# A change to a kernel

A Trainium2 kernel in raw Bass. Each change is traced through the code before it is run; then its result is given, and at the end why.

## The inputs

From the reference program:

~~~python
D_MODEL = 1024
BATCH = 1
SEQ = 1024
DEPTH = 2
N_META = 16
D_MIX = 1024
FOURIER_HEADS = 4
FOURIER_HEAD_DIM = 64
D_FOURIER = FOURIER_HEADS * FOURIER_HEAD_DIM
POOL_WINDOWS = (2, 4, 8, 16)
N_POOL_GROUPS = 4
POOL_GROUP_DIM = 64
D_POOL = N_POOL_GROUPS * POOL_GROUP_DIM
MLA_HEADS = 4
QK_NOPE_DIM = 128
QK_ROPE_DIM = 64
V_HEAD_DIM = 128
D_ATTN = MLA_HEADS * V_HEAD_DIM
Q_LORA_RANK = 384
KV_LORA_RANK = 256
ROPE_THETA = 10000.0
QUERY_BLOCK = 128
NORM_EPS = 1e-6
IN_SIZES = (D_FOURIER, D_FOURIER, D_POOL, D_POOL, Q_LORA_RANK, KV_LORA_RANK, QK_ROPE_DIM, D_ATTN)
D_IN = 2 * D_FOURIER + 2 * D_POOL + Q_LORA_RANK + KV_LORA_RANK + QK_ROPE_DIM + D_ATTN
DEPTH_2 = 1
PLE_DIM = 256
N_BRANCHES = 4
BRANCH_WIDTH = D_MODEL // 4
HEAD_DIM = 64
N_HEADS = BRANCH_WIDTH // HEAD_DIM
S5_GROUP_CH = 16
S5_GROUPS = BRANCH_WIDTH // S5_GROUP_CH
S5_STATE = 64
RWKV_DECAY_LORA = 64
RWKV_AAA_LORA = 64
RWKV_GATE_LORA = 128
D_FF = 4 * D_MODEL
QBLOCK = 128
LN_EPS = 1e-5
def setup_inputs(seed=0):
    out = dict(first_inputs(seed))
    for name, value in second_inputs(seed + 1).items():
        if name != "x":
            out[name + "_2"] = value
    return out
def setup_inputs(seed=0):
    import zlib
    import numpy as np
    out = dict(_drawn_inputs(seed))
    spreads = {}
    factors = {'q_norm_w': 3.501, 'kv_norm_w': 2.747}
    for name, (base, spread) in spreads.items():
        noise = np.random.default_rng([zlib.crc32(name.encode()), seed]).standard_normal(out[name].shape)
        drawn = base * np.exp(spread * noise) if base else spread * noise
        out[name] = __import__('jax').numpy.asarray(drawn.astype(out[name].dtype))
    for name, factor in factors.items():
        out[name] = (out[name] * factor).astype(out[name].dtype)
    return out
~~~

## The kernel

This version passes the check below. Parts that the changes do not touch are left out, as marked.

~~~python
from contextlib import ExitStack, contextmanager
from functools import partial
import math
import numpy as np
import concourse.bass as bass
from concourse import mybir
F32 = mybir.dt.float32
I32 = mybir.dt.int32
FR = mybir.dt.float32r
ACT = mybir.ActivationFunctionType
ALU = mybir.AluOpType
AX = mybir.AxisListType.X
P = 128
# ... lines 14 to 34 left out
F_IN, P_IN, CKV, CQ, KR, F_GATE, P_GATE, A_GATE = 0, 2, 4, 6, 9, 10, 12, 14
# ... lines 36 to 42 left out
        self.psum = ctx.enter_context(nc.psum_tensor("psum", [P, 8, 512], F32))
# ... lines 44 to 101 left out
        rows, m, cols = key
# ... lines 103 to 107 left out
        self.rows, self.last = rows, last
# ... lines 109 to 113 left out
        self.core, self.tiles, self.taken = core, tiles, 0
# ... lines 115 to 143 left out
    def product(self, g, k, acc, hi, lo, nch, ch, kt=KT):
        nc = self.core.nc
        for part, (w, x) in enumerate(((self.hi, hi), (self.hi, lo), (self.lo, hi))):
# ... lines 147 to 150 left out
def gemm(core, n, hi, lo, nch, ch, evac, src, rows, total, sq, coming, ahead, taken, heads):
# ... lines 152 to 155 left out
    with core.phase("x_hi", "x_lo", "squared", "totalled", "next_in") as \
            (block, x_hi, x_lo, squared, totalled, next_in):
        part = FirstTile(core, g0, acc[g0 % 2], hi, lo, nch, ch, src, x_hi, x_lo)
# ... lines 159 to 165 left out
        def _(sp):
            for dst, source in coming:
                sp.dma_start(dst, source).then_inc(next_in, 16)
# ... lines 169 to 212 left out
class FirstTile:
    def __init__(self, core, g, acc, hi, lo, nch, ch, src, x_hi, x_lo):
        self.core, self.g, self.acc, self.hi, self.lo, self.nch, self.ch = core, g, acc, hi, lo, nch, ch
        self.src, self.x_hi, self.x_lo = src, x_hi, x_lo
        self.done = 0
# ... lines 218 to 232 left out
    def scalar(self, act, pieces):
        for n in pieces:
            k, cols = self.pieces[n]
            self.core.nc.scalar.activation(self.hi(k)[:, cols], self.src(k)[:, cols], ACT.Copy).then_inc(self.x_hi, 1)
# ... lines 237 to 242 left out
class ScaledProducts:
    AHEAD = 4
    def __init__(self, core, n, hi, lo, src, scale, nch, ch, r, r_cols, rows, sq, follows):
        self.core, self.n, self.hi, self.lo, self.src, self.scale = core, n, hi, lo, src, scale
        self.nch, self.ch, self.r, self.r_cols = nch, ch, r, r_cols
        self.rows, self.sq = rows, sq
# ... lines 249 to 252 left out
    def begin(self, semaphores):
        (self.x_hi, self.x_lo, self.h_squared, self.h_totalled, self.sums_done, self.var_ready,
         self.r_ready) = semaphores
        self.g0 = self.core.weights.take(self.n)
        self.acc = [self.core.psum[:, 3 * b:3 * b + self.nch, 0:self.ch] for b in range(2)]
    def sync(self, sp, up_to=None, first=0):
# ... lines 259 to 287 left out
    def scalar_start(self, act, ready):
        for k in range(KT):
            ready(act, k)
            self.core.nc.scalar.activation(self.hi(k), self.src(k), ACT.Copy, scale=self.scale(k)).then_inc(self.x_hi, 1)
# ... lines 292 to 300 left out
        self.core.nc.vector.scalar_tensor_tensor(out=self.lo(k), in0=self.src(k), scalar=self.scale(k),
                                                 in1=self.hi(k).bitcast(F32), op0=ALU.mult, op1=ALU.subtract) \
# ... lines 303 to 338 left out
    def vector_tile(self, dve, m, dst, scale=1.0):
# ... lines 340 to 351 left out
def input_products(core, io, slots, more, hi, lo, h, vecs, r, tmp, ones, coming, comes_first, follows):
# ... lines 353 to 358 left out
    with core.phase(*x.SEMAPHORES, "squared", "totalled", "csums_done", "cvar_ready", "cr_ready", "c_normed",
                    "next_in", "row_step", "counts_in0", "counts_in1") as (block, *sems):
        squared, totalled, csums_done, cvar_ready, cr_ready, c_normed, next_in, row_step = sems[len(x.SEMAPHORES):-2]
        rows = InputRows(core, core.nc.vector, slots, more, row_step, sems[-2:])
        ready = comes_first(x, *sems[:len(x.SEMAPHORES)])
        @block.sync
        def _(sp):
            if x.g0:
                sp.wait_ge(core.weights.tile_done, x.g0)
            for dst, source in coming:
                sp.dma_start(dst, source).then_inc(next_in, 16)
# ... lines 370 to 483 left out
class PairedProducts:
# ... lines 485 to 492 left out
        self.core, self.io, self.hi, self.lo, self.w = core, io, hi, lo, core.weights
# ... lines 494 to 501 left out
        self.slots, self.before, last = [], [], {}
# ... lines 503 to 507 left out
    def begin(self, rows, scale, r, wait_plain, semaphores):
        self.rows, self.scale, self.r, self.wait_plain = rows, scale, r, wait_plain
        (pw_in0, pw_in1, self.w_sums, self.w_hi_done, self.w_lo_done, self.scaled, self.t_sums, self.t_hi_done,
         self.t_lo_done, self.done, self.copied, self.step, *self.stored) = semaphores
# ... lines 512 to 535 left out
    def quarter_free(self, eng, p, i):
        u = 4 * p + i
        if u >= 6:
            eng.wait_ge(self.stored[u % 6], 16 * (u // 6))
# ... lines 540 to 545 left out
    def store(self, sp, p, i, step):
# ... lines 547 to 549 left out
        sp.dma_start(self.io["proj2"][m][:, cols], self.quarter(p, i)).then_inc(self.stored[(4 * p + i) % 6], 16)
    def all_stored(self, eng):
        uses = 4 * self.n
        for n in range(6):
            eng.wait_ge(self.stored[n], 16 * ((uses - n + 5) // 6))
# ... lines 555 to 565 left out
    def scalar_weight(self, act, x):
# ... lines 567 to 571 left out
        if self.before[x] is not None:
            act.wait_ge(self.done, self.before[x] + 1)
        self.core.nc.scalar.activation(self.ring(self.w.hi, x), self.source(x), ACT.Copy).then_inc(self.w_hi_done, 1)
    def scalar_copy(self, act, p):
        act.wait_ge(self.done, 7 * p + 1)
# ... lines 577 to 586 left out
    def tensor_pair(self, pe, p):
        nc = self.core.nc
        for j in range(7):
# ... lines 590 to 597 left out
            dst = self.core.psum[:, self.bank(p, j), :]
# ... lines 599 to 608 left out
            last.then_inc(self.done, 1)
# ... lines 610 to 644 left out
    def vector_add(self, dve, p, j, dst, src):
        dve.wait_ge(self.done, 7 * p + j + 1)
# ... lines 647 to 652 left out
        self.core.nc.vector.scalar_tensor_tensor(out=self.quarter(p, i), in0=self.quarter(p, i), scalar=scale, in1=self.r[:, cols],
                                                 op0=ALU.mult, op1=ALU.mult).then_inc(self.step, 1)
    def vector_first(self, dve, p):
        before = self.STEPS * p
# ... lines 657 to 666 left out
        before = self.STEPS * p
# ... lines 668 to 679 left out
def branch_products(core, io, hi, lo, stage, sq, h_all, vecs, r, ones, pairs, s5, coming, comes_first):
# ... lines 681 to 687 left out
    with core.phase(*x.SEMAPHORES, "stored0", "stored1", "h_normed", "h_stored", "next_in", *PairedProducts.SEMAPHORES,
# ... lines 689 to 694 left out
        stored = [stored0, stored1]
# ... lines 696 to 700 left out
        def _(sp):
            sp.wait_ge(w.tile_done, g0)
            for dst, source in coming:
                sp.dma_start(dst, source).then_inc(next_in, 16)
# ... lines 705 to 729 left out
        def _(pool):
# ... lines 731 to 734 left out
            pool.wait_ge(pairs.done, max(n for n in range(7 * pairs.n)
# ... lines 736 to 744 left out
        def _(act):
            def store(m):
                x.wait_read_out(act, m)
                act.dma_start(io["proj2"][PLAIN2[m]], stage[:, m % 2, :]).then_inc(stored[m % 2], 16)
# ... lines 749 to 766 left out
            for b in range(2):
                act.wait_ge(stored[b], 16 * ((plain + 1 - b) // 2))
# ... lines 769 to 774 left out
            act.wait_ge(pairs.done, 7 * (pairs.n - 1) + pairs.S3 + 1)
# ... lines 776 to 778 left out
        def _(dve):
            def tile(m):
                if m >= 2:
                    dve.wait_ge(stored[m % 2], 16 * (m // 2))
# ... lines 783 to 838 left out
class BranchesEnded:
    def __init__(self, pairs, stored_rows, h_stored):
        self.pairs, self.stored_rows, self.h_stored = pairs, stored_rows, h_stored
    def stored(self, eng):
        for b in range(2):
            eng.wait_ge(self.stored_rows[b], 16 * ((len(PLAIN2) + 1 - b) // 2))
        self.pairs.all_stored(eng)
    def h_kept(self, eng):
        eng.wait_ge(self.h_stored, 16 * KT)
    def multiplied(self, eng):
        eng.wait_ge(self.pairs.done, 7 * self.pairs.n)
    def read_out(self, eng):
        eng.wait_ge(self.pairs.step, self.pairs.STEPS * self.pairs.n)
class GateTiles:
    def __init__(self, core, io, hi, lo, r, stage):
        self.core, self.io, self.hi, self.lo, self.r, self.stage = core, io, hi, lo, r, stage
# ... lines 855 to 858 left out
        self.stored = [core.sem("gate_stored0"), core.sem("gate_stored1")]
# ... lines 860 to 883 left out
    def vector(self, dve):
# ... lines 885 to 891 left out
        if x >= 2:
            dve.wait_ge(self.stored[c], 16 * t)
# ... lines 894 to 897 left out
    def sync(self, sp, tiles):
        w = self.core.weights
        for t in range(self.half_stored // 2, self.half_stored // 2 + tiles):
# ... lines 901 to 903 left out
            sp.dma_start(self.io["gates_kept"][t, :, 0:CH2], self.stage[:, 0, :]).then_inc(self.stored[0], 16)
            sp.wait_ge(w.acc_free[g % 2], g // 2 + 1)
            sp.dma_start(self.io["gates_kept"][t, :, CH2:], self.stage[:, 1, :]).then_inc(self.stored[1], 16)
# ... lines 907 to 911 left out
def load_rows(core, io, h, ident, ones, vecs, x, *semaphores):
    w = core.weights
    x.begin(semaphores)
# ... lines 915 to 936 left out
def output_product(core, h, mix, heads, hi, lo, sq, r, coming, x, *semaphores):
# ... lines 938 to 940 left out
    return gemm(core, KT, hi, lo, NC1, CH1, residual, lambda k: mix[:, k, :], lambda m: h[:, m, :], r,
                lambda b: sq[:, b, :], [coming], x.vector_ahead, lambda: x.begin(semaphores), heads=heads)
# ... lines 943 to 982 left out
def fourier_and_pool(core, io, layer, slots, mix, rope, vecs, tensors):
# ... lines 984 to 993 left out
    with core.phase("z_done", "z_saved", *[f"tab{t}" for t in range(NQ)], "time_done", "even_saved", "spectrum_ready",
# ... lines 995 to 1042 left out
        def _(act):
            for t in range(NQ):
                act.wait_ge(z_done, t + 1)
                nc.scalar.activation(z[:, t].rearrange("p j a n -> p (j a n)"), core.psum[0:QT, t % 2, :],
                                     ACT.Copy).then_inc(z_saved, 1)
# ... lines 1048 to 1051 left out
            for j in range(2):
                act.wait_ge(time_done, j + 1)
                even = evens[:, j, :]
                for half in range(2):
                    nc.scalar.activation(even[:, half * HA:half * HA + widths[half]],
                                         core.psum[:, 4 * j + half, 0:widths[half]],
                                         ACT.Copy).then_inc(even_saved, 1)
# ... lines 1059 to 1093 left out
class InputRows:
    PAD = 8
    def __init__(self, core, dve, slots, more, row_step, counts_in):
        self.core, self.dve, self.slots, self.row_step, self.counts_in = core, dve, slots, row_step, counts_in
# ... lines 1098 to 1102 left out
        self.done = 0
    def step(self, ins):
        self.done += 1
        ins.then_inc(self.row_step, 1)
        self.dve.wait_ge(self.row_step, self.done)
# ... lines 1108 to 1131 left out
        for rows, win in ((slice(0, 64), b), (slice(64, P), a)):
# ... lines 1133 to 1156 left out
def latent_heads(core, io, layer, slots, mix, rope, wqk, ident, tensors, first_tile):
# ... lines 1158 to 1181 left out
    with core.phase("pads_set", "wqk_in2", "wqk_in3", "job_done", "job_hi", "job_saved", "qr_step",
# ... lines 1183 to 1194 left out
        def _(pe):
# ... lines 1196 to 1216 left out
            def work(job):
# ... lines 1218 to 1236 left out
                else:
                    k0, src, kt = (3, CKV, 2) if kind == "kn" else (0, CQ, 3)
# ... lines 1239 to 1264 left out
        def _(act):
            for s in steps:
# ... lines 1267 to 1273 left out
                for job in head_jobs(s):
# ... lines 1275 to 1278 left out
                    if kind == "qr":
                        act.wait_ge(qr_ready, ropes[j] + 1)
                        nc.scalar.activation(qr_both[0:64, slot_of(n, c), :], qa[:], ACT.Copy).then_inc(job_hi, 1)
                    if kind == "qn":
                        nc.scalar.activation(qn_hi[:, slot_of(n, c), :], bank(j), ACT.Copy).then_inc(job_hi, 1)
                    if kind == "kn":
                        nc.scalar.activation(kn_hi[n % 2][:, chunk(c)], bank(j), ACT.Copy).then_inc(job_hi, 1)
                    if kind == "v":
                        nc.scalar.activation(v_hi[:, v_tiles(c), :], v_bank(j, c), ACT.Copy).then_inc(job_hi, 1)
# ... lines 1288 to 1298 left out
                if 1 <= s <= tiles:
# ... lines 1300 to 1303 left out
                    nc.scalar.activation(pT_hi[:, :, x % 3 * HT:(x % 3 + 1) * HT].rearrange("p (b t) n -> p b t n", b=3),
                                         turned, ACT.Copy).then_inc(turned_hi, 1)
# ... lines 1306 to 1406 left out
        rows = slice(64 * (g % 2), 64 * (g % 2) + 64)
# ... lines 1408 to 1431 left out
SC = 8
NCH = T2 // SC
S5_G = 16
S5_CH = 16
SHIFTS = 7
KSPAD = NCH // 2
def chain(eng, sem):
    done = [0]
    def link(ins):
        done[0] += 1
        ins.then_inc(sem, 1)
        eng.wait_ge(sem, done[0])
# ... lines 1444 to 1446 left out
def second_block(core, io, h_all, h_life, ones, ident, final_w, r, comes_first):
    nc = core.nc
    with core.scope():
        vecs = core.sb("vecs2", [P, int(V_END)])
        right = ExitStack()
        with core.scope():
# ... lines 1453 to 1457 left out
            with core.scope():
                stage, last_sq = core.sb("stage", [P, 2, T2]), core.sb("last_square", [P, TP])
                ended = branch_products(core, io, hi, lo, stage, last_sq[:], h_all, final_w, r, ones, pairs, s5,
                                        [(vecs[:], io["vec2"])], comes_first)
            h_life.close()
            ybr = right.enter_context(nc.sbuf_tensor("branches", [P, KT, T2], F32, side="right"))
            masks_life = ExitStack()
            masks = masks_life.enter_context(nc.sbuf_tensor("masks", [P, N_MASKS, P], F32, side="right"))
# ... lines 1466 to 1475 left out
class GatedBranches:
    def __init__(self, core, io, gates, ybr, y_hi, y_lo, ring, tmp, rows, hi, lo, x_lo):
        self.core, self.io, self.gates, self.ybr, self.y_hi, self.y_lo = core, io, gates, ybr, y_hi, y_lo
        self.ring, self.tmp, self.rows, self.hi, self.lo, self.x_lo = ring, tmp, rows, hi, lo, x_lo
# ... lines 1480 to 1491 left out
    def make(self):
        core, nc, w, io = self.core, self.core.nc, self.core.weights, self.io
        ybr, y_hi, y_lo, ring, tmp, rows = self.ybr, self.y_hi, self.y_lo, self.ring, self.tmp, self.rows
        with core.phase("gate_in0", "gate_in1", "gate_in2", "gate_in3", "y_hi", "y_lo", "values_done", "opened",
# ... lines 1496 to 1500 left out
            def _(sp):
                for m in range(N_GATES):
                    for b in range(2):
                        sp.wait_ge(self.gates.stored[b], 16 * (m + 1))
# ... lines 1505 to 1531 left out
            def _(act):
                def split(k):
                    nc.scalar.activation(y_hi[:, k, :], ybr[:, k, :], ACT.Copy).then_inc(y_hi_done, 1)
                def high(j, n=3, cols=slice(0, T2)):
                    act.wait_ge(added, 3 * j + n)
                    nc.scalar.activation(self.hi(j)[:, cols], rows(j)[:, cols], ACT.Copy).then_inc(merged_hi, 1)
# ... lines 1538 to 1550 left out
            def _(dve):
# ... lines 1552 to 1559 left out
                for b in range(2):
                    dve.wait_ge(self.gates.stored[b], 16 * N_GATES)
# ... lines 1562 to 1597 left out
def attention_branches(core, io, gates, masks, vecs, ybr):
# ... lines 1599 to 1650 left out
    with core.phase("at_f_in", "at_qk_s0", "at_qk_s1", "at_qk_f0", "at_qk_f1", "at_v_s", "at_v_f", "at_s5_in",
# ... lines 1652 to 1776 left out
        def _(act):
            step = chain(act, abs_step)
            nc.scalar.preload_act_table_set("natural_log_exp_and_others")
            def save_values(kind, hd):
# ... lines 1781 to 1783 left out
                nc.scalar.activation(v[:, kind, hd % 2, :], core.psum[:, 4, :], ACT.Copy).then_inc(v_saved, 1)
# ... lines 1785 to 1789 left out
            for i in range(count + 2):
# ... lines 1791 to 1811 left out
                if i >= 2:
# ... lines 1813 to 1815 left out
                    nc.scalar.activation(probT[:].rearrange("p t n -> p (t n)")[:, 0:width(i - 2)],
                                         core.psum[:, 4:6, :].rearrange("p a n -> p (a n)")[:, 0:width(i - 2)],
                                         ACT.Copy).then_inc(probT_saved, 1)
# ... lines 1819 to 1872 left out
def rwkv_branch(core, io, gates, masks, vecs, ybr):
# ... lines 1874 to 1881 left out
    KKN, BETA, LD, LREL = 0, 2, 4, 6
    A_, G_, BONUS = 0, 2, 4
# ... lines 1884 to 1891 left out
    with core.phase("zeroed", "rw_diff", "rw_mix", "rw_act", "rw_prod", "rw_saved", "lora_in", "rw_kk", "rw_sq",
# ... lines 1893 to 1960 left out
        def _(act):
# ... lines 1962 to 1968 left out
            for n in range(6):
# ... lines 1970 to 1972 left out
                if kind == 0:
                    ins = nc.scalar.activation(halves(rt(LD + j)), acc, ACT.Sigmoid, bias=vecs[:, V_W0 + j:V_W0 + j + 1])
                elif kind == 1:
                    ins = nc.scalar.activation(halves(ext[:, A_ + j, :]), acc, ACT.Sigmoid,
                                               bias=vecs[:, V_A0 + j:V_A0 + j + 1])
                else:
                    ins = nc.scalar.activation(halves(ext[:, G_ + j, :]), acc, ACT.Copy)
                ins.then_inc(saved, 1)
                if kind == 0:
                    act.wait_ge(saved, n + 1)
                    nc.scalar.activation(rt(LD + j), rt(LD + j), ACT.Copy, scale=DECAY_SCALE).then_inc(decay_ready, 1)
# ... lines 1984 to 2134 left out
def rwkv_chunks(core, gates, masks, raw, xs, mids, state, ybr, rows_kept):
    nc = core.nc
    psum = core.psum
# ... lines 2138 to 2174 left out
    with core.phase("c_zeroed", "c_diff", "c_exp", "c_scaled", "c_padded", "c_T", "c_Tsaved", "c_gram", "c_gsaved",
# ... lines 2176 to 2181 left out
        def _(act):
# ... lines 2183 to 2195 left out
            for c in range(-1, count + 1):
                for n in range(1, LEVELS):
                    if 0 <= c < count:
                        for g in range(2):
                            act.wait_ge(y_done, 12 * c + 2 * n + g - 1)
                            nc.scalar.activation(XY[:, 2 * g:2 * g + 2, :].rearrange("p h n -> p (h n)"),
                                                 psum[:, g, 0:256], ACT.Copy).then_inc(y_saved, 1)
                    if c >= 1 and n == 1:
                        act.wait_ge(rhs_done, c)
                        nc.scalar.activation(rhs[:, 0, :], psum[:, 4, 0:256], ACT.Copy).then_inc(rhs_saved, 1)
# ... lines 2206 to 2218 left out
                    if c + 1 < count and n == 3:
                        act.wait_ge(T_done, 2 * c + 3)
                        nc.scalar.activation(tm[:, (c + 1) % 2, 0:2].rearrange("p a j n -> p (a j n)"), psum[:, 6, :],
                                             ACT.Copy).then_inc(T_saved, 1)
                    if c + 1 < count and n == 4:
                        act.wait_ge(T_done, 2 * c + 4)
                        nc.scalar.activation(tm[:, (c + 1) % 2, 2].rearrange("p j n -> p (j n)"), psum[:, 7, 0:256],
                                             ACT.Copy).then_inc(T_saved, 1)
        @block.vector
        def _(dve):
            link = chain(dve, dve_step)
            def scale(h, i):
                now, old = half(h), half(h, 4)
                ins = None
                if i == 0:
                    dve.wait_ge(exp_done, 3 * h + 1)
                    ins = nc.vector.tensor_tensor(raw[:, 2:4, old], raw[:, 2:4, old], ybr[:, 4:6, now], ALU.mult)
                if i == 1:
                    ins = nc.vector.tensor_tensor(xs[:, 2:4, now], xs[:, 2:4, now], ybr[:, 4:6, now], ALU.mult)
                if i == 2:
                    dve.wait_ge(exp_done, 3 * h + 2)
                    ins = nc.vector.tensor_tensor(raw[:, 0:2, old], raw[:, 0:2, old], raw[:, 4:6, old], ALU.mult)
                if i == 3:
                    dve.wait_ge(exp_done, 3 * h + 3)
                    ins = nc.vector.tensor_tensor(xs[:, 0:2, now], xs[:, 0:2, now], raw[:, 6:8, old], ALU.mult)
                ins.then_inc(scaled_ready, 1)
# ... lines 2245 to 2291 left out
        def _(pool):
            def pad(c):
# ... lines 2294 to 2297 left out
                for i, src in ((0, b(c)), (1, k(c))):
                    dst = padded[:, i].rearrange("p (j e) n -> p j e n", e=2)
                    nc.gpsimd.tensor_copy(dst[0:64, :, 0, :], src[0:64]).then_inc(padded_ready, 1)
                    pool.wait_ge(padded_ready, 4 * c + 2 * i + 1)
                    nc.gpsimd.tensor_copy(dst[64:P, :, 1, :], src[64:P]).then_inc(padded_ready, 1)
# ... lines 2303 to 2316 left out
        def _(pe):
# ... lines 2318 to 2355 left out
            def end(c, step):
# ... lines 2357 to 2380 left out
                if step == 2:
                    pe.wait_ge(u_saved, c + 1)
                    pe.wait_ge(gram_saved, 5 * c + 5)
                    for j in range(2):
                        nc.tensor.matmul(psum[:, 4, j * P:(j + 1) * P], state[:, j, :], r(c)[:, j, :],
                                         start=True, stop=False)
                        for e in range(2):
                            hd = 2 * j + e
                            dst = psum[64 * e:64 * e + 64, 4, j * P:(j + 1) * P]
                            nc.tensor.matmul(dst, rhs[:, 1, hd * 64:(hd + 1) * 64], RBT[:, hd, :],
                                             start=False, stop=False)
                            last = nc.tensor.matmul(dst, time_major[:, 2, j, e * 64:(e + 1) * 64], RKT[:, hd, :],
# ... lines 2393 to 2440 left out
class S5Inputs:
    FIN_AT, SMALL_AT, LATE_AT, SHORT_AT = 44032, 52224, 57344, 192512
    def __init__(self, core, ident):
        self.core, self.ident = core, ident
        self.at = self.FIN_AT
        self.fin = self.home("s5_in", [P, 2, 8, P])
        assert self.at == self.SMALL_AT
        self.pw = self.home("s5_powers", [P, 2, SC + 1, 8])
        self.aw = self.home("s5_shift_powers", [P, 3, 7, 8])
        self.bb = self.home("s5_bbar", [P, 3, 8, S5_CH])
        self.at = self.SHORT_AT
        self.par = self.home("s5_par", [P, 3, 8])
        self.bc = self.home("s5_bc", [P, 4, 8, S5_CH])
        self.tmp = self.home("s5_tmp", [P, 16, 8])
        self.rnd = self.home("s5_round", [P, 8], I32)
        self.products = self.home("s5_products", [P, 2, 4 * 8])
        self.at = self.LATE_AT
        self.u = self.home("s5_u", [P, 2, T2])
        self.ug = self.home("s5_ug", [P, S5_G, NCH])
        self.kt = self.home("s5_scan_tmp", [P, 2, 2, T2])
        self.hout = self.home("s5_out", [P, 2, S5_G, (SC + 1) * S5_CH])
        self.glu = self.home("s5_glu", [P, 2, 2, P])
        self.scratch = core.place("s5_in_products", [P, 2, CH2], 188416)
    def home(self, name, shape, dt=F32):
        at = self.at
# ... lines 2466 to 2475 stand in the diff
    def load_rows(self, act, io):
        for m in range(2):
            act.dma_start(self.u[:, m, :], io["proj2"][P_S5 + m]).then_inc(self.u_in, 16)
            for i in range(SC):
                act.dma_start(self.ug[S5_CH * i:S5_CH * (i + 1), 8 * m:8 * m + 8, :],
                             io["proj2"][P_S5 + m].rearrange("(g c) (i n) -> i c g n", g=8, i=SC)[i]) \
                    .then_inc(self.u_in, 16)
    def wait_rows(self, eng):
        eng.wait_ge(self.u_in, 16 * 2 * (SC + 1))
    def scalar_clear(self, act):
        for e in range(2):
            rows = slice(64 * e, 64 * e + 64)
            for part in range(2):
                out = self.hout[rows, part].rearrange("p (t e) n -> p t e n", e=2)[:, :, 1 - e, :]
                self.core.nc.scalar.activation(out, self.ident[rows, 0:1].unsqueeze(2).broadcast_to(out.shape), ACT.Copy,
                                               scale=0.0).then_inc(self.out_cleared, 1)
    def scalar_step(self, act):
        act.wait_ge(self.par_in, 16)
        self.core.nc.scalar.activation(self.tmp[:, 0, :], self.par[:, 2, :], ACT.Exp).then_inc(self.exp_ready, 1)
    def scalar_angle(self, act):
# ... lines 2496 to 2502 left out
        self.link = link = chain(dve, self.stepped)
        def tt(o, a, b_, op):
            link(nc.vector.tensor_tensor(o, a, b_, op))
# ... lines 2506 to 2508 left out
        self.tt, self.ts = tt, ts
    def cmul(self, out_re, out_im, ar, ai, br, bi, p, q):
        tt = self.tt
# ... lines 2512 to 2519 left out
        nc, tt, ts, link, rnd = self.core.nc, self.tt, self.ts, self.link, self.rnd
# ... lines 2521 to 2529 left out
        for part in (6.28125, 0.0019350051879882812, 3.0199159819999247e-07):
# ... lines 2531 to 2534 left out
    def vector_coefficients(self, dve, part):
        nc, tt, ts, link, pw, bb, bc = self.core.nc, self.tt, self.ts, self.link, self.pw, self.bb, self.bc
        lre, lim = self.par[:, 0, :], self.par[:, 1, :]
        (_, mag, _, _, sn, sh, den, nr, fre, fim, t1, t2, _, rdn, _, _) = (self.tmp[:, i, :] for i in range(16))
        lbr, lbi = pw[:, 0, 1, :], pw[:, 1, 1, :]
# ... lines 2540 to 2560 left out
        def wide(ap):
            return ap.unsqueeze(2).broadcast_to([P, 8, S5_CH])
        if part == 2:
            dve.wait_ge(self.bc_in, 16)
            tt(bb[:, 0], wide(fre), bc[:, 0], ALU.mult)
            tt(bb[:, 2], wide(fim), bc[:, 1], ALU.mult)
            tt(bb[:, 0], bb[:, 0], bb[:, 2], ALU.subtract)
            tt(bb[:, 1], wide(fre), bc[:, 1], ALU.mult)
            tt(bb[:, 2], wide(fim), bc[:, 0], ALU.mult)
            tt(bb[:, 1], bb[:, 1], bb[:, 2], ALU.add)
    def vector_powers(self, dve, n):
        nc, link, pw = self.core.nc, self.link, self.pw
        if n == 1:
            link(nc.vector.memset(pw[:, 0, 0, :], 1.0))
            link(nc.vector.memset(pw[:, 1, 0, :], 0.0))
        some, last = slice(1, n + 1), [pw[:, q, n, :].unsqueeze(1).broadcast_to([P, n, 8]) for q in range(2)]
        s1, s2 = (self.products[:, q, 0:n * 8].rearrange("p (n t) -> p n t", t=8) for q in range(2))
        p = self.cmul(None, pw[:, 1, n + 1:2 * n + 1, :], pw[:, 0, some, :], pw[:, 1, some, :], last[0], last[1],
                      s1, s2)
        link(nc.vector.tensor_copy(pw[:, 0, n + 1:2 * n + 1, :], p))
    def vector_shift_powers(self, dve, which):
        nc, link, pw, aw = self.core.nc, self.link, self.pw, self.aw
        t1, t2 = self.tmp[:, 10, :], self.tmp[:, 11, :]
        if which[0] == 1:
            link(nc.vector.tensor_copy(aw[:, 0:2, 0, :], pw[:, :, SC, :]))
        for n in which:
            p = self.cmul(None, aw[:, 1, n, :], aw[:, 0, n - 1, :], aw[:, 1, n - 1, :], aw[:, 0, n - 1, :],
                          aw[:, 1, n - 1, :], t1, t2)
            link(nc.vector.tensor_copy(aw[:, 0, n, :], p))
        if which[-1] == 6:
# ... lines 2591 to 2599 stand in the diff
            return pw[:, q, n0:n1, :].rearrange("p n t -> p t n").unsqueeze(3).broadcast_to([P, 8, w, S5_CH])
        def coeff(i):
            return bc[:, i].unsqueeze(2).broadcast_to([P, 8, w, S5_CH])
        a, c2 = (kt[:, 0, q, 0:8 * w * S5_CH].rearrange("p (t x) -> p t x", t=8) for q in range(2))
        a4, c4 = (ap.rearrange("p t (n c) -> p t n c", n=w) for ap in (a, c2))
        tt(a4, powers(part), coeff(2), ALU.mult)
        tt(c4, powers(1 - part), coeff(3), ALU.mult)
# ... lines 2607 to 2621 stand in the diff
            t = slice(4 * half, 4 * half + 4)
            pr, pi = (pw[:, q, SC - 1::-1, t].rearrange("p i t -> p t i").unsqueeze(3).broadcast_to([P, 4, SC, S5_CH])
                      for q in range(2))
            br, bi = (bb[:, q, t].unsqueeze(2).broadcast_to([P, 4, SC, S5_CH]) for q in range(2))
            s1, s2, out = (ap.rearrange("p (t i c) -> p t i c", t=4, i=SC) for ap in (
                self.scratch[:, 0, :], self.scratch[:, 1, :], flat(fin[:, part, t])))
            tt(s1, pr, bi if part else br, ALU.mult)
            tt(s2, pi, br if part else bi, ALU.mult)
            tt(out, s1, s2, ALU.add if part else ALU.subtract)
def s5_branch(core, io, gates, masks, vecs, ybr, inputs, ended, ident, coming):
    nc = core.nc
    x = inputs
    u, kt, fin = x.u, x.kt, x.fin
    toe = core.sb("s5_toeplitz", [P, S5_G, P])
    glu = x.glu
    assert nc.sbuf_base <= x.FIN_AT
    finT = ybr[:, BR_S5:BR_S5 + 2, :].rearrange("p a (t n) -> p a t n", t=8)
    ks = [ybr[:, 2 + 3 * n:5 + 3 * n, :].rearrange("p a t -> p (a t)")
          .rearrange("p (q t n) -> p q t n", q=2, t=8) for n in range(2)]
    gates.two = True
    (g_saved, l_saved, dve_step, toe_in, rest_in) = s5_states(core, io, gates, ident, x, finT, toe, ks, ended,
                                                               [(glu[:], io["s5_glu_w"])] + coming)
    ug, hout = x.ug, x.hout
    final = ks[SHIFTS % 2]
    yg = fin.rearrange("p a t n -> p (a t) n")
    y = kt[:, 0]
    z = kt[:, 1]
    def by_chunk(row):
        return row.rearrange("p (i c) -> p c i", i=SC)
    with core.phase("yg_done", "yg_saved", "y_out0", "y_out1", "y_in0", "y_in1", "ys_saved", "gelu_ready", "glu_done", "glu_ready",
# ... lines 2652 to 2655 left out
        def _(sp):
# ... lines 2657 to 2659 left out
            for j in range(2):
                sp.wait_ge(y_out[j], 16)
                for g in range(8):
                    sp.dma_start(y[S5_CH * g:S5_CH * (g + 1), j, :].rearrange("c (i n) -> c i n", i=SC),
                                 io["s5_outputs"][j].rearrange("(i c) g n -> g c i n", i=SC)[g]).then_inc(y_in[j], 16)
# ... lines 2665 to 2674 left out
        def _(pe):
            pe.wait_ge(g_saved, 4)
            pe.wait_ge(l_saved, 4)
            pe.wait_ge(toe_in, 16 * SC)
            pe.wait_ge(dve_step, 2 * 16 * SHIFTS)
            for q in range(4):
                for g in range(4 * q, 4 * q + 4):
                    dst = core.psum[:, q, (g % 4) * P:(g % 4 + 1) * P]
                    nc.tensor.matmul(dst, toe[:, g, :], ug[:, g, :], start=True, stop=False)
                    for part in range(2):
                        last = nc.tensor.matmul(dst, hout[:, part, g, S5_CH:], final[:, part, g // 2, KSPAD - 1:KSPAD - 1 + NCH],
# ... lines 2686 to 2698 left out
        def _(act):
            for q in range(4):
                act.wait_ge(yg_done, q + 1)
                nc.scalar.activation(yg[:, 4 * q:4 * q + 4, :].rearrange("p g n -> p (g n)"), core.psum[:, q, :],
                                     ACT.Copy).then_inc(yg_saved, 1)
# ... lines 2704 to 2711 left out
        def _(dve):
# ... lines 2713 to 2718 left out
                gates.vector(dve)
            for m in range(2):
                dve.wait_ge(glu_ready, m + 1)
                nc.vector.tensor_tensor(ybr[:, BR_S5 + m, :].rearrange("p (c i) -> p c i", i=SC), by_chunk(z[:, m, :]),
                                        by_chunk(y[:, m, :]), ALU.mult).then_inc(s5_done, 1)
            for _half in range(3):
                gates.vector(dve)
def s5_states(core, io, gates, ident, x, finT, toe, ks, ended, coming):
    nc = core.nc
    fin, ug, bb, hout, kt, aw = x.fin, x.ug, x.bb, x.hout, x.kt, x.aw
    toe_row = kt.rearrange("p a b n -> p (a b n)")[0:S5_CH, 0:S5_G * P].rearrange("p (g n) -> p g n", g=S5_G)
    with core.phase("f_T", "f_Tsaved", "g_done", "g_saved", "toe_in", "l_done", "l_saved", "k_dve", "rest_in",
                    "cleared", "toe_cleared") as \
            (block, fT, fT_saved, g_done, g_saved, toe_in, l_done, l_saved, dve_step, rest_in, cleared, toe_cleared):
        def g_bank(q):
            return (4, 5, 0, 1)[q]
        @block.sync
        def _(sp):
            ended.stored(sp)
# ... lines 2738 to 2743 stand in the diff
            sp.wait_ge(g_saved, 4)
            for i in range(SC):
                sp.dma_start(toe[S5_CH * i:S5_CH * (i + 1), :, S5_CH * i:P],
                             toe_row[:, :, 0:P - S5_CH * i]).then_inc(toe_in, 16)
            gates.sync(sp, 9)
# ... lines 2749 to 2754 stand in the diff
            gates.tensor(pe, 2 * KT)
            ended.read_out(pe)
            for q in range(4):
                if q >= 2:
                    pe.wait_ge(fT_saved, q - 1)
                for n in range(4):
                    last = nc.tensor.transpose(core.psum[:, 2 + q % 2, n * P:(n + 1) * P],
                                               fin[:, q // 2, 4 * (q % 2) + n, :], ident[:])
                last.then_inc(fT, 1)
            x.wait_rows(pe)
            for part in range(2):
                pe.wait_ge(fT_saved, 2 * part + 2)
                for t in range(8):
                    for e in range(2):
                        last = nc.tensor.matmul(
                            core.psum[64 * e:64 * e + 64, 2 * part + t // 4, (t % 4) * P:(t % 4 + 1) * P],
                            finT[:, part, t, 64 * e:64 * e + 64], ug[:, 2 * t + e, :], start=True, stop=True)
# ... lines 2772 to 2777 stand in the diff
                for g in range(4 * q, 4 * q + 4):
                    dst = core.psum[0:S5_CH, g_bank(q), (g % 4) * P:(g % 4 + 1) * P]
                    nc.tensor.matmul(dst, bb[:, 0, g // 2, :], hout[:, 0, g, 0:P], start=True, stop=False)
                    last = nc.tensor.matmul(dst, bb[:, 1, g // 2, :], hout[:, 1, g, 0:P], start=False, stop=True)
                last.then_inc(g_done, 1)
# ... lines 2783 to 2798 stand in the diff
                    nc.scalar.activation(ks[0][:, part, :, KSPAD:].rearrange("p (a t) n -> p a t n", a=2)[:, a],
                                         core.psum[:, 2 * part + a, :].rearrange("p (t n) -> p t n", t=4), ACT.Copy) \
                        .then_inc(l_saved, 1)
            nc.scalar.activation(toe[:], ident[:, 0:1].unsqueeze(2).broadcast_to(toe.shape), ACT.Copy, scale=0.0) \
                .then_inc(toe_cleared, 1)
            for q in range(4):
                act.wait_ge(g_done, q + 1)
                nc.scalar.activation(toe_row[:, 4 * q:4 * q + 4, :].rearrange("p g n -> p (g n)"),
                                     core.psum[0:S5_CH, g_bank(q), :], ACT.Copy).then_inc(g_saved, 1)
        @block.vector
        def _(dve):
            done = [0]
            def shifted(dst, part, x, factor, add, t):
                if done[0] >= 16:
                    dve.wait_ge(dve_step, done[0] - 15)
                nc.vector.scalar_tensor_tensor(out=dst[:, part, t, KSPAD:], in0=x, scalar=factor[:, t:t + 1], in1=add,
                                               op0=ALU.mult, op1=ALU.add).then_inc(dve_step, 1)
                done[0] += 1
                if done[0] > 20 and done[0] % 12 == 8:
                    gates.vector(dve)
            x.vector_outs(dve)
            ended.stored(dve)
# ... lines 2821 to 2824 left out
            for n in range(SHIFTS):
                src, dst, d = ks[n % 2], ks[1 - n % 2], 1 << n
                back = slice(KSPAD - d, KSPAD + NCH - d)
                for part in range(2):
                    for t in range(8):
                        shifted(dst, part, src[:, 0, t, back], aw[:, part, n], src[:, part, t, KSPAD:], t)
                for part in range(2):
                    for t in range(8):
                        shifted(dst, part, src[:, 1, t, back], aw[:, 2 - 2 * part, n], dst[:, part, t, KSPAD:], t)
# ... lines 2834 to 2883 left out
def output_halves(core, io, block, branches, h_tiles, h_in, hi, lo, merged_lo, kept, norms, mlp):
# ... lines 2885 to 2887 left out
    with core.phase("other_done", "other_free", "swept", "swept_free") as (block, other_done, other_free, swept, swept_free):
# ... lines 2889 to 3003 left out
        def _(dve):
            def residual(half, m, out, done):
                norm = norms[half]
                if m < 2:
                    nc.vector.scalar_tensor_tensor(out=norm.x(m), in0=norm.x(m), scalar=float(ALPHA), in1=out,
                                                   op0=ALU.mult, op1=ALU.add).then_inc(done, 1)
                else:
                    nc.vector.tensor_tensor(norm.x(m), norm.x(m), out, ALU.add).then_inc(done, 1)
# ... lines 3012 to 3087 left out
class HalfNorm:
# ... lines 3089 to 3092 left out
    def __init__(self, core, half, tiles, rows, small, bank, g, b, out, ones, ident, semaphores):
        self.core, self.half, self.tiles, self.sm, self.bank = core, half, tiles, small, bank
        self.heads, self.rows, self.squares = rows
        self.g, self.b, self.out, self.ones, self.ident = g, b, out, ones, ident
        (self.early, self.c_summed, self.c_ready, self.shifted, self.late_shifted, self.squared, self.late, self.sq_added,
         self.summed, self.small, self.root, self.diag, self.spread, self.scaled, self.subtracted, self.ready, *rest) = semaphores
# ... lines 3099 to 3118 left out
    def shift_pair(self, dve, k, bank, done):
        dve.wait_ge(self.c_summed, 1)
        self.core.nc.vector.scalar_tensor_tensor(
            out=self.x(k, 2), in0=self.core.psum[:, bank:bank + 1, :].broadcast_to([P, 2, CH2]), scalar=-1.0 / (KT // 2 * P),
            in1=self.x(k, 2), op0=ALU.mult, op1=ALU.add).then_inc(done, 1)
# ... lines 3124 to 3180 left out
    def subtract(self, dve, k, scaled, n=2):
# ... lines 3182 to 3185 left out
    def copy_shift(self, act):
        act.wait_ge(self.spread, 2)
        self.core.nc.scalar.activation(self.row(self.SHIFT), self.psum(1), ACT.Copy).then_inc(self.copied, 1)
# ... lines 3189 to 3194 left out
        self.core.nc.scalar.activation(self.x(k), self.x(k), ACT.Identity, bias=self.b(k), scale=self.g(k)) \
            .then_inc(self.ready, 1)
    def store(self, sp, order):
        for n, k in enumerate(order):
            sp.wait_ge(self.ready, n + 1)
            cols = slice(self.half * CH2, (self.half + 1) * CH2)
            sp.dma_start(self.out[:, k, cols], self.tiles[:, k, cols]).then_inc(self.stored, 16)
class BlockMlp:
# ... lines 3203 to 3211 left out
    def __init__(self, core, io, x, x_hi, x_lo, hidden, total, r, values, firsts, norms, semaphores):
        self.core, self.io, self.x, self.x_hi, self.x_lo, self.hidden = core, io, x, x_hi, x_lo, hidden
        self.total, self.firsts, self.norms = total, firsts, norms
        self.pT, self.w_values = values
        (in0, in1, in2, self.w_summed, self.w_high, self.w_low, self.chunk_done, self.x_summed, self.x_high, self.x_low,
         self.kept, self.added, self.relued, self.hidden_21, self.hidden_done, self.tail_added, self.gate_open,
         self.values_in, self.values_done, self.gated) = semaphores
# ... lines 3219 to 3236 left out
        self.ended = {double[4]: e for e, double in enumerate(self.doubles) if double[4] is not None}
        act_ops = {0: (2, 1, 1, 0, 0, 0, 0), 1: (0,) * 7}
        dve_ops = {0: (0, 1, 1, 2, 1, 2, 1), 1: (2, 2, 2, 2, 1, 2, 1)}
        self.act_ops, self.dve_ops, self.banks, self.before, latest = [0], [0], [], [], {4: None, 0: None, 2: None}
# ... lines 3241 to 3332 left out
        return self.slot(self.core.weights.sums, j) if self.where(j)[2] in self.SUMS else self.raw[j % 3][:, 0:4]
# ... lines 3334 to 3361 left out
    def wait_term(self, eng, n, u, block):
# ... lines 3363 to 3365 left out
        if i >= 7:
            done = 2 * ((i - 7) % 2) + u + 1
            if block == (1, 0):
                eng.wait_ge(self.hidden_21, 4 * half + done)
            else:
                eng.wait_ge(self.hidden_done, 12 * half + {(0, 0): 0, (0, 1): 4, (1, 1): 8}[block] + done)
# ... lines 3372 to 3383 left out
    def part_sum(self, dve, n, u):
        q = self.product_of(n)
        if self.SIGNS[q]:
            for block in self.TERMS[q]:
                self.wait_term(dve, n, u, block)
            done = self.pieces(n) - 2 + u
            if done:
                dve.wait_ge(self.x_low, done)
# ... lines 3392 to 3427 left out
        w, psum = self.core.weights, self.core.psum
# ... lines 3429 to 3464 left out
        self.core.nc.scalar.activation(self.first_part(e, below, c), self.bank_pair(e), ACT.Copy, scale=scale) \
# ... lines 3466 to 3469 left out
        part = self.first_part(e, below, c)
# ... lines 3471 to 3473 left out
        part = self.total_part(e, below, c)
# ... lines 3475 to 3491 left out
    def make(self, block):
        nc, core, w = self.core.nc, self.core, self.core.weights
        before, after = self.firsts
# ... lines 3495 to 3499 left out
        def _(sp):
# ... lines 3501 to 3509 left out
            sp.wait_ge(zero.stored, 16 * KT)
            sp.wait_ge(one.stored, 16 * KT)
# ... lines 3512 to 3931 left out
        core = Core(nc, ctx)
# ... lines 3933 to 3942 left out
        core.weights = Weights(core, tiles)
# ... lines 3944 to 3968 left out
~~~

## The check

Each version is built for the chip and then run in the instruction-level simulator with its race detector on. The run must end, and the outputs must be finite and agree with the reference within bounds. A version can fail by a data race, a semaphore race, a deadlock, NaN or inf, wrong values, a read of memory that it has not written, or a refusal by the build. The simulator fills memory that was never written with NaN and refuses most reads of bytes that still belong to an earlier tile.

## Change 1, to the kernel above

~~~diff
--- before.py
+++ after.py
@@ -2466,10 +2466,10 @@
         self.at += -(-4 * math.prod(shape[1:]) // 64) * 64
         return self.core.place(name, shape, at, dt)
     SEMAPHORES = ("s5_dve", "s5_exp", "s5_ang", "s5_sin", "s5_par_in", "s5_bc_in", "s5_u_in",
-                  "s5_out_made", "s5_out_cleared")
+                  "s5_out_made", "s5_out_cleared", "s5_pool")
     def begin(self, semaphores):
         (self.stepped, self.exp_ready, self.ang_ready, self.sin_ready, self.par_in, self.bc_in,
-         self.u_in, self.out_made, self.out_cleared) = semaphores
+         self.u_in, self.out_made, self.out_cleared, self.pool_step) = semaphores
     def sync_parameters(self, sp, io):
         sp.dma_start(self.par[:], io["s5_par"]).then_inc(self.par_in, 16)
         sp.dma_start(self.bc[:], io["s5_bc"]).then_inc(self.bc_in, 16)
@@ -2591,9 +2591,33 @@
             link(nc.vector.tensor_scalar(aw[:, 2], aw[:, 1], -1.0, None, ALU.mult))
     def vector_outs(self, dve):
         for n0, n1 in ((0, SC), (SC, SC + 1)):
-            for part in range(2):
-                self.vector_out(dve, n0, n1, part)
-    def vector_out(self, dve, n0, n1, part):
+            self.vector_out(dve, n0, n1)
+    POOL_STEPS = 10
+    def gpsimd_outs(self, pool):
+        nc, pw, bc, hout = self.core.nc, self.pw, self.bc, self.hout
+        done = 0
+        for n0, n1 in ((0, SC), (SC, SC + 1)):
+            w = n1 - n0
+            a, c2 = (self.kt[:, 1, q, 0:8 * w * S5_CH].rearrange("p (t n c) -> p t n c", t=8, n=w) for q in range(2))
+            for q, out in ((1, a), (0, c2)):
+                power = pw[:, q, n0:n1, :].rearrange("p n t -> p t n").unsqueeze(3).broadcast_to([P, 8, w, S5_CH])
+                coeff = bc[:, 2 + (1 - q)].unsqueeze(2).broadcast_to([P, 8, w, S5_CH])
+                if done:
+                    pool.wait_ge(self.pool_step, done)
+                nc.gpsimd.tensor_tensor(out, power, coeff, ALU.mult).then_inc(self.pool_step, 1)
+                done += 1
+            pool.wait_ge(self.pool_step, done)
+            nc.gpsimd.tensor_tensor(a, a, c2, ALU.add).then_inc(self.pool_step, 1)
+            done += 1
+            pool.wait_ge(self.pool_step, done)
+            for e in range(2):
+                rows = slice(64 * e, 64 * e + 64)
+                dst = hout[rows, 1].rearrange("p (t e) n -> p t e n", e=2)[:, :, e, n0 * S5_CH:n1 * S5_CH]
+                nc.gpsimd.tensor_scalar(dst.rearrange("p t (n c) -> p t n c", n=w), a[rows], -1.0, None, ALU.mult) \
+                    .then_inc(self.pool_step, 1)
+                done += 1
+        pool.wait_ge(self.pool_step, self.POOL_STEPS)
+    def vector_out(self, dve, n0, n1, part=0):
         nc, tt, link, pw, bc, kt, hout = self.core.nc, self.tt, self.link, self.pw, self.bc, self.kt, self.hout
         w = n1 - n0
         def powers(q):
@@ -2607,15 +2631,11 @@
         for e in range(2):
             rows = slice(64 * e, 64 * e + 64)
             dst = hout[rows, part].rearrange("p (t e) n -> p t e n", e=2)[:, :, e, n0 * S5_CH:n1 * S5_CH]
-            if part == 0:
-                tt(dst, a[rows], c2[rows], ALU.subtract)
+            ins = nc.vector.tensor_tensor(dst, a[rows], c2[rows], ALU.subtract)
+            if n0 and e:
+                ins.then_inc(self.out_made, 1)
             else:
-                ins = nc.vector.scalar_tensor_tensor(out=dst, in0=a[rows], scalar=-1.0, in1=c2[rows],
-                                                     op0=ALU.mult, op1=ALU.subtract)
-                if n0 and e:
-                    ins.then_inc(self.out_made, 1)
-                else:
-                    link(ins)
+                link(ins)
     def vector_in(self, dve, part):
         tt, pw, bb, fin = self.tt, self.pw, self.bb, self.fin
         for half in range(2):
@@ -2738,6 +2758,7 @@
             ended.h_kept(sp)
             gates.sync(sp, 1)
             sp.wait_ge(x.out_made, 1)
+            sp.wait_ge(x.pool_step, x.POOL_STEPS)
             for dst, source in coming:
                 sp.dma_start(dst, source).then_inc(rest_in, 16)
             sp.wait_ge(toe_cleared, 1)
@@ -2749,6 +2770,7 @@
         @block.gpsimd
         def _(pool):
             ended.multiplied(pool)
+            x.gpsimd_outs(pool)
             gates.gpsimd(pool, 10)
         @block.tensor
         def _(pe):
@@ -2772,6 +2794,7 @@
                 last.then_inc(l_done, 1)
             pe.wait_ge(x.out_made, 1)
             pe.wait_ge(x.out_cleared, 4)
+            pe.wait_ge(x.pool_step, x.POOL_STEPS)
             for q in range(4):
                 if q == 2:
                     pe.wait_ge(l_saved, 2)
@@ -2783,16 +2806,16 @@
             gates.tensor(pe, 18 * KT)
         @block.scalar
         def _(act):
-            ended.stored(act)
             ended.h_kept(act)
+            for q in range(4):
+                act.wait_ge(fT, q + 1)
+                nc.scalar.activation(finT[:, q // 2, 4 * (q % 2):4 * (q % 2) + 4, :].rearrange("p t n -> p (t n)"),
+                                     core.psum[:, 2 + q % 2, :], ACT.Copy).then_inc(fT_saved, 1)
             for n in range(2):
                 pads = ks[n][:, :, :, 0:KSPAD].rearrange("p q t n -> p (q t) n")
                 nc.scalar.activation(pads, ident[:, 0:1].unsqueeze(2).broadcast_to(pads.shape), ACT.Copy, scale=0.0) \
                     .then_inc(cleared, 1)
-            for q in range(4):
-                act.wait_ge(fT, q + 1)
-                nc.scalar.activation(finT[:, q // 2, 4 * (q % 2):4 * (q % 2) + 4, :].rearrange("p t n -> p (t n)"),
-                                     core.psum[:, 2 + q % 2, :], ACT.Copy).then_inc(fT_saved, 1)
+            ended.stored(act)
             for part in range(2):
                 act.wait_ge(l_done, part + 1)
                 for a in range(2):
~~~

### Trace

1. Hunks in diff order.
   - `SEMAPHORES` and `begin` gain `s5_pool` / `pool_step` at the end.
   - `vector_outs` makes only part 0. The new `gpsimd_outs` makes part 1 on GpSimd, with scratch `kt[:, 1, q]` and output `hout[:, 1]`.
   - `vector_out` drops its part-1 arm and increments `out_made` on its last part-0 subtract.
   - `sync` waits for `pool_step` >= 10 before the `coming` DMAs.
   - `gpsimd` calls `gpsimd_outs` between `ended.multiplied` and `gates.gpsimd(pool, 10)`.
   - `tensor` waits for `pool_step` >= 10 before the `g_done` matmuls.
   - `scalar` writes `finT` first, then the `ks` pads, and waits `ended.stored` only after both.

2. Semaphore list. Nine names become ten, and `begin` unpacks ten targets in the same order, the new one last. The call that slices `sems` for S5 is left out. A slice by `len(SEMAPHORES)` carries the tenth along, as `input_products` does for its own class, but this one is not printed.

3. Arithmetic on GpSimd. The old part 1 was `powers(1)*coeff(2)` in `a`, `powers(0)*coeff(3)` in `c2`, then `a * -1 - c2`. The loop `((1, a), (0, c2))` gives q=1 with `bc[:, 2]` in `a`, and q=0 with `bc[:, 3]` in `c2`. It adds them and multiplies by -1.0, so the result is -(a + c2), the same value up to rounding. Columns are `n0*16:n1*16`: 0:128, then 128:144. Width 8\*8\*16 = 1024 fills one `kt[:, 1, q]` row if T2 is 1024, which `P * SC` suggests; the second round uses 128. Values agree.

4. Semaphore count on GpSimd.
   - Round one: op 1 has no wait, op 2 waits 1, the add waits 2, the two negations wait 3; total 5.
   - Round two: op 1 waits 5, so the negations that read `a` have ended before `a` is overwritten. Op 2 waits 6, the add waits 7, the negations wait 8; total 10.

   `POOL_STEPS = 10` matches, and the last wait holds the queue until all are done. GPSIMD cores are not ordered by consecutive instructions, according to the Trainium skill (GPSIMD Engine Reference), but here each dependent pair has a wait and partitions stay with their core anyway. Only GpSimd increments this semaphore in the printed code.

5. Operand rules. All operands are SBUF, so the ban on PSUM for GpSimd is not touched. Each pattern has a partition dim and three free dims, in the two products the same shapes the Vector engine took. The negations start at partitions 0 and 64 on both input and output. The scalar is an immediate. Legal as far as printed.

6. `vector_out` ending. For n0=0 both subtracts go through `link`. For n0=8, e=0 links and e=1 increments `out_made`. Exactly one increment reaches the waits for 1. The default `part=0` serves `powers(part)` and `powers(1 - part)`, so part 0 is unchanged.

7. Vector against GpSimd on the same bytes. Vector uses `kt[:, 0, q]` and `hout[:, 0]`; GpSimd uses `kt[:, 1, q]` and `hout[:, 1]`. `scalar_clear` writes slots `1 - e` of `hout`, GpSimd writes slots `e`. All disjoint. `toe_row` covers 16\*128 = 2048 elements, which is `kt[:, 0]` alone, and ACT writes it only after `g_done`, behind `out_made` and `pool_step`.

8. What lay under `kt[:, 1]` before? Homes from 57344: `u` 8192 bytes to 65536, `ug` 8192 to 73728, `kt` 16384 to 90112, `hout` 18432 to 108544. GpSimd's scratch is 81920 to 90112, and its output 99328 to 108544. Vector wrote on either side, in `kt[:, 0]` and `hout`, without `ended.stored`, so that neighbourhood looks like matmul operands rather than rows waiting for DMA. The 32768 bytes from `u` to the end of `kt` fit one 8-tile operand of width 1024. GpSimd first waits `pairs.done` for all `7 * n` matmul groups, which frees operands. Placement of `hi`, `lo` and the pair ring is left out; if a Vector read were the last use there, `multiplied` would not cover it. The evidence leans the other way.

9. Who orders GpSimd's reads of `pw` and `bc`? Vector makes `pw` in the earlier phase through `link`, which waits for each completion; it also waits `bc_in`. GpSimd itself waits neither `s5_dve` nor `bc_in`. If the phase ends with a meeting of all engines, Vector arrives with those writes complete, and GpSimd starts afterwards. The code of `core.phase` is left out. The printed tail waits in `ended` are for DMAs and for last, unlinked instructions. `vector_outs` runs in the new phase, where the powers must already be complete. Without that meeting the order would have to come through GpSimd's waits on other engines' work; it stays the main uncertainty.

10. Overwrite of `pw` and `bc` later. `coming` may land on the short-lived homes from 192512 (`masks` lies on the right side). `sync` now waits both `out_made` and `pool_step` 10, so GpSimd's reads end before those DMAs begin.

11. Scalar reorder. `finT` and the pads lie in `ybr`, on the right side, taken just after `h_life.close()`. `ended.h_kept` comes first and covers the DMAs that read `h_all`. Could the proj2 stores also read there? `h_all` is still being stored whole, so store slots inside it are unlikely; `stage` is a left-side tensor from `core.sb`. `toe`, which may reuse left space, is still written after `ended.stored`. `fT` follows `ended.read_out(pe)`, so Vector's pair steps are past as well.

12. Deadlock question. ACT waits `fT` before clearing the pads. PE raises `fT` after `gates.tensor(pe, 2 * KT)` and `read_out`; for q=2 it needs `fT_saved` 1, which ACT gives after q=0. PE's transposes need no pad. GpSimd waits only `pairs.done` and its own steps before `gates.gpsimd`, so it always reaches the gate work. `sync` does `gates.sync(sp, 1)` before the new wait, and GpSimd's outs need nothing from `sync`. If PE's first gate tile needs GpSimd, it is merely delayed. No cycle.

13. Matmul operands. PE reads `hout[:, 1]` only after `pool_step` 10, `out_cleared` 4 and `out_made` 1. The later phase reads `hout` behind `g_saved` 4, which follows those matmuls.

14. Weighing. Every printed dependency of the moved work has a wait with the right number, and values match. The riskiest new access is GpSimd's first read of `pw` and `bc`, with its write into `kt[:, 1]`. `ended.multiplied(pool)` closes the write; the read rests on the linked Vector chain, handed on to GpSimd in lines not printed. A data race is the leading alternative. The forecast is a pass.

Verdict before the run: it passes the check (chance of passing: 71 in 100).

### Result

The version passed the check. It also gave the right result on a Trainium2 chip.

## Why change 1 passed

A near version failed with a data race:

~~~text
RaceCondition: Single-core race (core 0)
WRITE(masks) without proper synchronization with prior op READ(s5_bc_107) which is Pool instruction #185, but this WRITE is only synchronized with Pool instructions through #184. The current op is SDMA packets on HWDGE queue of SP (qSPDynamicHW) engines 0,1,2,3,4,5,6,7,8,9,10,11,12,13,14,15 (#168 on engine 0).
Prior Instruction I-12821 :  PL TensorTensor wait:S[pair_done_9]>=63 out=[dt.float32@s5_scan_tmp_119_set+2048:[[4096, 128], [1, 1024]]] in=[dt.float32@s5_powers_99_set+72:[[144, 128], [1, 8], [8, 8], [0, 16]], dt.float32@s5_bc_107_set+256:[[512, 128], [16, 8], [0, 8], [1, 16]]] op=AluOpType.mult  update:S[s5_pool_9]++1
[cut]
~~~

From that version to this one:

~~~diff
--- before.py
+++ after.py
@@ -2593,4 +2593,5 @@
         for n0, n1 in ((0, SC), (SC, SC + 1)):
             self.vector_out(dve, n0, n1)
+    POOL_STEPS = 10
     def gpsimd_outs(self, pool):
         nc, pw, bc, hout = self.core.nc, self.pw, self.bc, self.hout
@@ -2616,5 +2617,5 @@
                     .then_inc(self.pool_step, 1)
                 done += 1
-        self.pool_steps = done
+        pool.wait_ge(self.pool_step, self.POOL_STEPS)
     def vector_out(self, dve, n0, n1, part=0):
         nc, tt, link, pw, bc, kt, hout = self.core.nc, self.tt, self.link, self.pw, self.bc, self.kt, self.hout
@@ -2758,4 +2759,5 @@
             gates.sync(sp, 1)
             sp.wait_ge(x.out_made, 1)
+            sp.wait_ge(x.pool_step, x.POOL_STEPS)
             for dst, source in coming:
                 sp.dma_start(dst, source).then_inc(rest_in, 16)
@@ -2793,5 +2795,5 @@
             pe.wait_ge(x.out_made, 1)
             pe.wait_ge(x.out_cleared, 4)
-            pe.wait_ge(x.pool_step, x.pool_steps)
+            pe.wait_ge(x.pool_step, x.POOL_STEPS)
             for q in range(4):
                 if q == 2:
~~~

The change moves the last readers of `pw` and `bc` for part 1 to GpSimd, while SP's `coming` DMAs may write over `bc`, which lies among the short-lived homes from `SHORT_AT`. `out_made` now marks only Vector's part 0, so it says nothing about GpSimd.

What keeps the order is `sp.wait_ge(x.pool_step, x.POOL_STEPS)` before `sp.dma_start(dst, source)`. The ten GpSimd operations each increment `pool_step` on completion, and the count of ten is `POOL_STEPS = 10`.

The near version lacked that SP wait. Its message names the pair: an SP queue write of `masks` against Pool instruction #185, I-12821, which reads `s5_bc_107` at +256 and `s5_powers_99` at +72. That is `bc[:, 2]` with `pw[:, 1]`, the first product of `gpsimd_outs`. SP was ordered only through Pool #184.

Before the change part 1 ran on Vector, and its linked chain ended in `out_made`, so `sp.wait_ge(x.out_made, 1)` covered every reader of `bc`.

The rule comes from the message and the code: a DMA that overwrites bytes another engine has read must be synchronized with that reader's completion.

The trace in hindsight. Step 10 decided it: `sync` waits both `out_made` and `pool_step` 10 before the DMAs, and the near run fails exactly there.

Step 4 is false in "partitions stay with their core anyway". The second negation starts at partition 64 on `a[rows]`, and cores are counted from the operand's start, so core 0 serves partitions 64 to 79, which core 4 wrote in the add. The waits for 3 and 8 before the negations order this, so its conclusion stands.

The recounted addresses in step 8 hold.

Steps 2, 8, 9 and 11 rested partly on left-out lines. The pass settles, for the simulator, the semaphore slice, the order of GpSimd's reads of `pw` and `bc` after Vector's writes, and the scalar reorder; step 10's guess that `coming` lands on the homes from 192512 is confirmed by the message for `bc`. Its heading goes too far in naming `pw`, which is placed from `SMALL_AT`, 52224, and which the message does not report as overwritten.

To carry over. When work that reads a buffer moves to another engine, find each later DMA that overwrites that buffer and check that its issuing engine is synchronized with the new reader's completion, for instance by a wait on its count, and not only with the engine that did the work before.
